# A change to a kernel

A Trainium2 kernel in raw Bass. Each change is traced through the code before it is run; then its result is given, and at the end why.

## The inputs

From the reference program:

~~~python
D_MODEL = 1024
BATCH = 1
SEQ = 512
DEPTH = 2
N_A_LAYERS = DEPTH // 2
N_B_LAYERS = DEPTH - N_A_LAYERS
EPS = 1e-5
N_MOD = 9
D_FF = 2816
FFN_HALF = 0.5
SSM_EXPAND = 2
D_INNER = SSM_EXPAND * D_MODEL
SSM_HEADDIM = 64
SSM_HEADS = D_INNER // SSM_HEADDIM
SSM_GROUPS = 8
SSM_STATE = 128
CONV_WIDTH = 4
CHUNK = 128
CONV_DIM = D_INNER + 2 * SSM_GROUPS * SSM_STATE
IN_PROJ_DIM = D_INNER + CONV_DIM + SSM_HEADS
ATT_HEADS = 16
KV_HEADS = 4
HEAD_DIM = 64
WINDOW = 128
kernel_name = "yoco_mamba2_swa_sink_macaron_adaln"
_drawn_inputs = setup_inputs
def setup_inputs(seed: int = 0) -> dict:
    key = jax.random.key(seed)
    ks = jax.random.split(key, 32)
    f32 = jnp.float32
    nrm = lambda k, shape, s: jax.random.normal(k, shape, f32) * s
    D = D_MODEL
    dt0 = jnp.exp(jax.random.uniform(ks[10], (N_A_LAYERS, SSM_HEADS), f32,
                                     np.log(1e-3), np.log(1e-1)))
    dt_bias = dt0 + jnp.log(-jnp.expm1(-dt0))
    return {
        "x": nrm(ks[0], (BATCH, SEQ, D), 1.0),
        "c": nrm(ks[1], (BATCH, D), 1.0),
        "ffn_norm_w": 1.0 + nrm(ks[2], (DEPTH, 2, D), 0.02),
        "ffn_w_gu": nrm(ks[3], (DEPTH, 2, D, 2 * D_FF), D ** -0.5),
        "ffn_w_down": nrm(ks[4], (DEPTH, 2, D_FF, D), D_FF ** -0.5),
        "mod_w": nrm(ks[5], (DEPTH, D, N_MOD * D), 0.5 * D ** -0.5),
        "mod_b": nrm(ks[6], (DEPTH, N_MOD * D), 0.02),
        "mix_norm_w": 1.0 + nrm(ks[7], (DEPTH, D), 0.02),
        "ssm_w_in": nrm(ks[8], (N_A_LAYERS, D, IN_PROJ_DIM), D ** -0.5),
        "ssm_conv_w": nrm(ks[9], (N_A_LAYERS, CONV_WIDTH, CONV_DIM), CONV_WIDTH ** -0.5),
        "ssm_conv_b": nrm(ks[11], (N_A_LAYERS, CONV_DIM), 0.02),
        "ssm_dt_bias": dt_bias,
        "ssm_a_log": jnp.log(jax.random.uniform(ks[12], (N_A_LAYERS, SSM_HEADS), f32, 1.0, 16.0)),
        "ssm_d": 1.0 + nrm(ks[13], (N_A_LAYERS, SSM_HEADS), 0.1),
        "ssm_norm_w": 1.0 + nrm(ks[14], (N_A_LAYERS, D_INNER), 0.02),
        "ssm_w_out": nrm(ks[15], (N_A_LAYERS, D_INNER, D), D_INNER ** -0.5),
        "kv_norm_w": 1.0 + nrm(ks[16], (D,), 0.02),
        "kv_mod_w": nrm(ks[17], (D, 2 * D), 0.5 * D ** -0.5),
        "kv_mod_b": nrm(ks[18], (2 * D,), 0.02),
        "w_kv": nrm(ks[19], (D, 2 * KV_HEADS * HEAD_DIM), D ** -0.5),
        "b_kv": nrm(ks[20], (2 * KV_HEADS * HEAD_DIM,), 0.02),
        "attn_w_q": nrm(ks[21], (N_B_LAYERS, D, ATT_HEADS * HEAD_DIM), D ** -0.5),
        "attn_b_q": nrm(ks[22], (N_B_LAYERS, ATT_HEADS * HEAD_DIM), 0.02),
        "attn_sinks": nrm(ks[23], (N_B_LAYERS, ATT_HEADS), 0.5),
        "attn_w_o": nrm(ks[24], (N_B_LAYERS, ATT_HEADS * HEAD_DIM, D), (ATT_HEADS * HEAD_DIM) ** -0.5),
        "attn_b_o": nrm(ks[25], (N_B_LAYERS, D), 0.02),
        "final_norm_w": 1.0 + nrm(ks[26], (D,), 0.02),
    }
def setup_inputs(seed=0):
    import zlib
    import numpy as np
    out = dict(_drawn_inputs(seed))
    spreads = {}
    factors = {'ffn_norm_w': 8.0,
     'mix_norm_w': 6.58,
     'ssm_conv_b': 21.217,
     'ssm_d': 200.0,
     'ssm_norm_w': 26.613,
     'kv_norm_w': 21.356,
     'kv_mod_b': 8.0,
     'b_kv': 64.0,
     'attn_b_q': 8.0,
     'attn_sinks': 200.0,
     'attn_b_o': 64.0,
     'final_norm_w': 23.397}
    for name, (base, spread) in spreads.items():
        noise = np.random.default_rng([zlib.crc32(name.encode()), seed]).standard_normal(out[name].shape)
        drawn = base * np.exp(spread * noise) if base else spread * noise
        out[name] = __import__('jax').numpy.asarray(drawn.astype(out[name].dtype))
    for name, factor in factors.items():
        out[name] = (out[name] * factor).astype(out[name].dtype)
    return out
~~~

## The kernel

This version passes the check below. Parts that the changes do not touch are left out, as marked.

~~~python
from contextlib import ExitStack
import concourse.bass as bass
from concourse import mybir
F32 = mybir.dt.float32
F32R = mybir.dt.float32r
ALU = mybir.AluOpType
ACT = mybir.ActivationFunctionType
AX = mybir.AxisListType
P = 128
D = 1024
T = 512
DT = D // P
FF = 2816
FT = FF // P
# ... lines 15 to 20 left out
RING = 4
ONE = 1
SLAB = 8 * P
GU_SLABS = 2 * FT
DOWN_SPJ = 3
# ... lines 26 to 32 left out
S_IN = S_FFN0 + FFN_SLABS
# ... lines 34 to 56 left out
SSM_CONV = GROUPS * 4 * 5
NSSM = SSM_CONV + 16 + 16
NROWS_S = 2 * HEADS
NROWS_A = KV * HDIM + QH
FIRST_LINE = 1248
BLOCKED_FROM = {0: 4, 1: 4, 2: 2, 3: 3}
# ... lines 63 to 75 stand in the diff
        def sem(name):
            return ctx.enter_context(nc.semaphore(name))
        def sb(stack, name, shape, dt=F32):
            return stack.enter_context(nc.sbuf_tensor(name, shape, dt))
        ones = sb(ctx, "ones", [P, P])
        eps = sb(ctx, "eps", [P, 1])
# ... lines 82 to 84 left out
        scale_col = sb(ctx, "scale_col", [P, DT])
        gate_col = sb(ctx, "gate_col", [P, DT])
        att_rows = sb(ctx, "att_rows", [P, NROWS_A])
        ones_r = sb(ctx, "ones_r", [P, P], F32R)
        sb(ctx, "to_line", [P, FIRST_LINE - (2 * P + 8 + 24 + NCOLS + 6 + NMOD * DT + 2 * DT + NROWS_A)])
        with ExitStack() as s:
# ... lines 91 to 96 stand in the diff
        w_lo_sb = sb(ctx, "w_lo_sb", [P, RING, SLAB], F32R)
        tmp = sb(ctx, "tmp", [P, 2, T])
        with ExitStack() as s:
            up_parts = sb(s, "up_parts", [P, 4, H])
            side_parts = sb(s, "side_parts", [P, 2, 2, H])
        sumsq = sb(ctx, "sumsq", [P, T])
        rstd = sb(ctx, "rstd", [P, T])
# ... lines 104 to 106 left out
        with ExitStack() as s:
            mod_raw = sb(s, "mod_raw", [P, 2, D])
            a_hi = sb(s, "a_hi", [P, FT, T], F32R)
            a_lo = sb(s, "a_lo", [P, FT, T], F32R)
# ... lines 111 to 130 left out
                after = sb(r, "after", [P, P])
# ... lines 132 to 148 left out
            k_all = sb(s, "k_all", [P, 2, T])
# ... lines 150 to 165 left out
        bank = [ctx.enter_context(nc.psum_tensor(f"bank{i}", [P, T], F32)) for i in range(8)]
        raw_loaded = [sem(f"raw_loaded{i}") for i in range(RING)]
        w_hi, w_lo, slab_used = sem("w_hi"), sem("w_lo"), sem("slab_used")
# ... lines 169 to 179 left out
        col_step = sem("col_step")
        half_done = sem("half_done")
        ss_step, sq_ready, x_ready, stat_done, rs_step = (
            sem("ss_step"), sem("sq_ready"), sem("x_ready"), sem("stat_done"), sem("rs_step"))
        t_ready, h_hi_ready, h_lo_ready = sem("t_ready"), sem("h_hi_ready"), sem("h_lo_ready")
        silu_done, a_ready, a_hi_ready, a_lo_ready = (
# ... lines 186 to 191 stand in the diff
        x_rows = nc.dram_tensor("x_rows", (P, DT * T), F32, kind="Internal").ap()
        block = ctx.enter_context(nc.Block())
        def load_slab(sp, n, slot):
            sp.wait_ge(w_lo, n - RING + 1)
            sp.dma_start(raw[:, slot, :], w_stream[n]).then_inc(raw_loaded[slot], 16)
        def prep_hi(act, b4, l, width=SLAB):
            s = l % RING
            act.wait_ge(raw_loaded[s], 16 * (b4 + l // RING) + 16)
            act.wait_ge(slab_used, 4 * b4 + l + 1)
            nc.scalar.activation(w_hi_sb[:, s, 0:width], raw[:, s, 0:width], ACT.Copy).then_inc(w_hi, 1)
        def prep_lo(dve, b4, l, width=SLAB):
            s = l % RING
            dve.wait_ge(w_hi, 4 * b4 + l + 1)
            nc.vector.tensor_tensor(w_lo_sb[:, s, 0:width], raw[:, s, 0:width], w_hi_sb[:, s, 0:width],
                                    ALU.subtract).then_inc(w_lo, 1)
        def product3(ps, s_hi, s_lo, m_hi, m_lo, start, stop):
            nc.tensor.matmul(ps, s_hi, m_hi, start=start, stop=False)
            nc.tensor.matmul(ps, s_hi, m_lo, start=False, stop=False)
            return nc.tensor.matmul(ps, s_lo, m_hi, start=False, stop=stop)
        def use_slab(pe, b4, l, ps, m_hi, m_lo, k0=0, tiles=8, ktiles=8, ready=None):
            s = l % RING
            pe.wait_ge(w_lo, 4 * b4 + l + 1)
# ... lines 214 to 219 left out
            mm.then_inc(slab_used, 1)
        half = (slice(0, T // 2), slice(T // 2, T))
# ... lines 222 to 231 left out
        def use_pair_half(pe, b4, l, banks, m_hi, m_lo, hf, ready=None, stat=None):
            for k in range(8):
# ... lines 234 to 238 left out
                for q in range(2):
                    s = l + q
                    if k == 0:
                        pe.wait_ge(w_lo, 4 * b4 + s + 1)
                    mm = product3(banks[q][:, half[hf]], w_hi_sb[:, s, w], w_lo_sb[:, s, w],
                                  m_hi[:, k, half[hf]], m_lo[:, k, half[hf]], k == 0, k == 7)
                    if k == 7 and hf == 1:
                        mm.then_inc(slab_used, 1)
        def use_pair(pe, b4, l, banks, m_hi, m_lo, ready=None):
            for k in range(8):
# ... lines 249 to 251 left out
                for q in range(2):
                    s = (l + q) % RING
                    if k == 0:
                        pe.wait_ge(w_lo, 4 * b4 + l + q + 1)
# ... lines 256 to 272 left out
        def load_mod(sp, m, slot, first=False):
# ... lines 274 to 276 left out
        def square(act, st, j):
            act.wait_ge(x_ready, x_before(st) + j + 1)
            nc.scalar.activation(tmp[:, 0, :], x[:, j, :], ACT.Square).then_inc(sq_ready, 1)
# ... lines 280 to 285 left out
        def clear_sum(dve):
            nc.vector.memset(sumsq[:, :], 0.0)
            nc.vector.memset(tmp[:, 0, :], 0.0).then_inc(ss_step, 1)
        def add_square(dve, st, j):
            dve.wait_ge(sq_ready, ONE + x_before(st) + j)
            dve.wait_ge(ss_step, ss_before(st) + j + 1)
            nc.vector.tensor_tensor(sumsq[:, :], sumsq[:, :], tmp[:, 0, :], ALU.add).then_inc(ss_step, 1)
# ... lines 293 to 302 left out
        def rstd_scalar(act, st, hf=None):
            at = slice(0, T) if hf is None else half[hf]
# ... lines 305 to 316 left out
        def norm_vector(dve, st, hs, sh, hi, lo, hf=None, between=None):
            at = slice(0, T) if hf is None else half[hf]
# ... lines 319 to 335 left out
        def norm_scalar(act, hs, sh, hi, hf=None, between=None):
            at = slice(0, T) if hf is None else half[hf]
# ... lines 338 to 408 left out
        def turn_over_scalar(act, st, hs, sh, hi, n1, late=False):
# ... lines 410 to 426 left out
        def turn_over_vector(dve, st, hs, sh, hi, lo, n1, gate, late=False):
            def between(j):
                if j == 2 and late:
                    prep_lo(dve, n1 // 4, 1)
                if j == 2 and st == PAIR:
                    dve.wait_ge(slab_used, RING + n1 - 1)
                    pair_update_half(dve, 1)
                if j == 4:
                    dve.wait_ge(slab_used, RING + n1)
# ... lines 436 to 440 left out
        def pair_update_half(dve, hf):
            j = DT - 2
            nc.vector.scalar_tensor_tensor(x[:, j, half[hf]], bank[4][:, half[hf]], mod[:, M_GMB, j:j + 1],
                                           x[:, j, half[hf]], ALU.mult, ALU.add).then_inc(x_ready, 1)
        def update_half(dve, ps, gate, hf):
            nc.vector.scalar_tensor_tensor(x[:, DT - 1, half[hf]], ps[:, half[hf]], gate, x[:, DT - 1, half[hf]],
                                           ALU.mult, ALU.add).then_inc(x_ready, 1)
        def widths(l, spj):
            return 6 * P if spj == DOWN_SPJ and l % spj == spj - 1 else SLAB
        def last_tile_tensor(pe, n, spj, ps, m_hi, m_lo, ktiles, st, stat_after):
            for hf in range(2):
                for s in range(spj):
                    r = (n + s) % RING
                    if hf == 0:
                        pe.wait_ge(w_lo, n + s + 1)
                    for k in range(8 * s, min(8 * s + 8, ktiles)):
                        w = slice((k - 8 * s) * P, (k - 8 * s + 1) * P)
                        mm = product3(ps[hf][:, half[hf]], w_hi_sb[:, r, w], w_lo_sb[:, r, w],
                                      m_hi[:, k, half[hf]], m_lo[:, k, half[hf]], k == 0, k == ktiles - 1)
                        if hf == 1 and k == stat_after:
                            stat_tensor(pe, st, 0)
                    if hf == 1:
# ... lines 463 to 470 stand in the diff
                    use_slab(pe, n0 // 4, j * spj + s, bank[4 + j % 2][:, :], m_hi, m_lo, 8 * s,
                             min(8, ktiles - 8 * s), ktiles, ready if j == 0 else None)
            if spj == 1:
                pe.wait_ge(x_ready, x_before(st) + DT - 2)
            last_tile_tensor(pe, n0 + spj * (DT - 1), spj, (bank[5], bank[7]), m_hi, m_lo, ktiles, st, stat_after)
        def log_exp_tables():
# ... lines 477 to 485 stand in the diff
                        continue
                    if j < DT - 1 or l < spj * j + RING:
                        prep_hi(act, n0 // 4, l, widths(l, spj))
                if j < DT - 1:
# ... lines 490 to 498 stand in the diff
                    if v is not None:
                        mod_block(dve, v, at + s)
                    l = j * spj + s + 2
                    if last and l >= DT * spj:
                        continue
                    if j < DT - 1 or l < spj * j + RING:
                        prep_lo(dve, n0 // 4, l, widths(l, spj))
                if v is not None:
                    for k in range(at + spj, 8 if j % 2 else 5):
                        mod_block(dve, v, k)
                    if j % 2 == 1:
                        mod_collect(dve, v)
                add_square(dve, st, j)
                if j < DT - 1:
                    dve.wait_ge(slab_used, RING + n0 + (j + 1) * spj)
                    nc.vector.scalar_tensor_tensor(x[:, j, :], bank[4 + j % 2][:, :], gate(j), x[:, j, :],
                                                   ALU.mult, ALU.add).then_inc(x_ready, 1)
                else:
                    dve.wait_ge(half_done, st)
                    update_half(dve, bank[5], gate(j), 0)
            if mod0 is not None:
                dve.wait_ge(mod_col, mod0 + MOD_DOWN)
# ... lines 521 to 538 left out
        def down_mod(mod0):
            return None if mod0 is None else mod0 + MOD_GU
# ... lines 541 to 543 left out
        def first_quad(pe):
            def pair_step(u, k):
                pe.wait_ge(h_lo_ready, k + 1)
                w = slice(k * P, (k + 1) * P)
                for l in range(2 * u, 2 * u + 2):
                    if k == 0:
                        pe.wait_ge(w_lo, l + 1)
                    mm = product3(bank[l][:, :], w_hi_sb[:, l, w], w_lo_sb[:, l, w], h_hi[:, k, :], h_lo[:, k, :],
                                  k == 0, k == 7)
                    if k == 7:
                        mm.then_inc(slab_used, 1)
# ... lines 555 to 601 left out
        def turns_of(k, mod0, halved):
            turns = []
            for i in range(FT // 2):
                at = i - int(halved)
# ... lines 606 to 608 left out
        def is_full(k, i):
            return i in BLOCKED_UP[k]
# ... lines 611 to 618 left out
        def blocked_tensor(pe, k, n0, i):
            n, start = n0 + 4 * i, i == BLOCKED_FROM[k]
            t0 = 4 * BLOCKED_FFN.index(k)
            def block(ps, at, slot, w_half, m_hi, m_lo):
                for q in range(4):
                    w = slice(w_half * HALF_SLAB + q * P, w_half * HALF_SLAB + (q + 1) * P)
                    mm = product3(ps[:, half[at]], w_hi_sb[:, slot, w], w_lo_sb[:, slot, w], m_hi[:, q, :], m_lo[:, q, :],
                                  q == 0, q == 3)
                return mm
            def tiles_of(u, m, start):
                p17, p26, p45, p3 = bank[4 * u:4 * u + 4]
# ... lines 630 to 705 left out
        def sum_s3(dve, k, n0, i, u):
# ... lines 707 to 709 left out
            a21 = raw[:, 2 * u, 0:HALF_SLAB]
            nc.vector.tensor_tensor(a21, a21, raw[:, 2 * u + 1, 0:HALF_SLAB], ALU.subtract).then_inc(s_sum, 1)
        def sum_q(dve, k, i, u):
# ... lines 713 to 715 left out
            a22 = raw[:, 2 * u, HALF_SLAB:SLAB]
            nc.vector.tensor_tensor(a22, a22, raw[:, 2 * u, 0:HALF_SLAB], ALU.subtract).then_inc(s_sum, 1)
        def sum_x(dve, k, i, u):
            dve.wait_ge(s_sum, 3 * blocked_before(k, i, u) + 2)
            a1 = raw[:, 2 * u + 1, :].rearrange("p (b w) -> p b w", b=2)
# ... lines 721 to 738 left out
        def token_hi(act, k, n):
            act.wait_ge(t_sum, 8 * BLOCKED_FFN.index(k) + (7, 6, 5, 8)[n])
            to, at = ((t2_hi, b22), (t3_hi, b12), (t1_hi, b11), (t4_hi, b21))[n]
            nc.scalar.activation(to, at, ACT.Copy).then_inc(t_hi_ready, 1)
        def token_lo(dve, k, n):
            dve.wait_ge(t_hi_ready, 4 * BLOCKED_FFN.index(k) + n + 1)
            to, at, hi = ((t2_lo, b22, t2_hi), (t3_lo, b12, t3_hi), (t1_lo, b11, t1_hi), (t4_lo, b21, t4_hi))[n]
            nc.vector.tensor_tensor(to, at, hi, ALU.subtract).then_inc(t_lo_ready, 1)
        def keep_first(act, k, i, u):
            act.wait_ge(part_done, 6 * blocked_before(k, i, u) + 1)
            if i > BLOCKED_FROM[k] and k < 2:
                act.wait_ge(a_lo_ready, ONE + FT * k + 2 * i - 1)
            elif i > BLOCKED_FROM[k] and same_before(k, i, u) >= 0:
                act.wait_ge(joined, 5 * same_before(k, i, u) + 1)
            nc.scalar.activation(side(k, u, 1), bank[4 * u][:, half[0]], ACT.Copy).then_inc(part_kept, 1)
        def join(dve, k, n0, i, u, n):
            m, parts = blocked_before(k, i, u), parts_of(u)
            p17, p26, p45, p3 = bank[4 * u:4 * u + 4]
            def pair_of(ps):
                return ps[:, :].rearrange("p (b t) -> p b t", b=2)
            def twice(part):
                return part.unsqueeze(1).broadcast_to([P, 2, H])
            if n == 0:
                dve.wait_ge(part_kept, m + 1)
                dve.wait_ge(part_done, 6 * m + 3)
                if u == 0 and is_full(k, i - 1):
                    dve.wait_ge(a_ready, ONE + FT * k + 2 * i)
                op = nc.vector.tensor_tensor(parts[:, 0:2, :], pair_of(p26), twice(side(k, u, 1)), ALU.add)
            elif n == 1:
                dve.wait_ge(part_done, 6 * m + 4)
                dve.wait_ge(joined, 5 * m + 1)
                op = nc.vector.tensor_tensor(side(k, u, 0), p17[:, half[1]], parts[:, 1, :], ALU.add)
            elif n == 2:
                dve.wait_ge(part_done, 6 * m + 6)
                dve.wait_ge(joined, 5 * m + 2)
# ... lines 774 to 776 left out
            else:
                dve.wait_ge(slab_used, RING + n0 + 4 * i + 2 * u + 2)
                dve.wait_ge(joined, 5 * m + 3)
                op = nc.vector.tensor_tensor(parts[:, 1, :], p3[:, half[0]], parts[:, 1, :], ALU.add)
            op.then_inc(joined, 1)
        def silu_parts(act, k, i):
            act.wait_ge(joined, 5 * blocked_before(k, i) + 5)
            nc.scalar.activation(gate_parts[:, :, :], gate_parts[:, :, :], ACT.Silu).then_inc(part_silu, 1)
        def times_up(dve, k, n0, i, u):
            dve.wait_ge(part_silu, gates_before(k, i) + 1)
            dve.wait_ge(slab_used, RING + n0 + 4 * i + 3 + u)
            nc.vector.tensor_tensor(up_parts[:, 2 * u:2 * u + 2, :], gate_parts[:, 2 * u:2 * u + 2, :],
                                    up_bank[u][:, :].rearrange("p (b t) -> p b t", b=2), ALU.mult).then_inc(a_ready, 1)
        def times_hi(act, k, i, u):
            f = 2 * i + u
            act.wait_ge(a_ready, ONE + FT * k + f + 1)
            nc.scalar.activation(a_hi[:, f, :].rearrange("p (b t) -> p b t", b=2), up_parts[:, 2 * u:2 * u + 2, :],
                                 ACT.Copy).then_inc(a_hi_ready, 1)
        def times_lo(dve, k, i, u):
            f = 2 * i + u
            dve.wait_ge(a_hi_ready, FT * k + f + 1)
            nc.vector.tensor_tensor(a_lo[:, f, :].rearrange("p (b t) -> p b t", b=2), up_parts[:, 2 * u:2 * u + 2, :],
                                    a_hi[:, f, :].rearrange("p (b t) -> p b t", b=2), ALU.subtract).then_inc(a_lo_ready, 1)
        def pair_times(dve, k, i):
            dve.wait_ge(part_silu, gates_before(k, i) + 1)
            dve.wait_ge(joined, 5 * blocked_before(k, i, 1) + 5)
            nc.vector.tensor_tensor(up_parts[:, :, :], up_parts[:, :, :], gate_parts[:, :, :], ALU.mult).then_inc(a_ready, 2)
        def pair_of_tiles(a, i):
            return a[:, 2 * i:2 * i + 2, :].rearrange("p a (b t) -> p (a b) t", b=2)
        def pair_hi(act, k, i):
            act.wait_ge(a_ready, ONE + FT * k + 2 * i + 2)
            nc.scalar.activation(pair_of_tiles(a_hi, i), up_parts[:, :, :], ACT.Copy).then_inc(a_hi_ready, 2)
        def pair_lo(dve, k, i):
            dve.wait_ge(a_hi_ready, FT * k + 2 * i + 2)
            nc.vector.tensor_tensor(pair_of_tiles(a_lo, i), up_parts[:, :, :], pair_of_tiles(a_hi, i),
                                    ALU.subtract).then_inc(a_lo_ready, 2)
        def blocked_scalar(act, k, n0, i):
            b4, start, more = n0 // RING + i, i == BLOCKED_FROM[k], is_blocked(k, i + 1)
            if not start:
                hi_x(act, k, n0, i, 0)
                if is_full(k, i - 1):
                    keep_first(act, k, i, 0)
# ... lines 819 to 827 stand in the diff
                nc.scalar.activation(a_hi[:, 2 * i - 1, :], tmp[:, 1, :], ACT.Copy).then_inc(a_hi_ready, 1)
                hi_x(act, k, n0, i, 0)
                token_hi(act, k, 3)
            if is_full(k, i):
                if not is_full(k, i - 1):
                    hi_a1(act, k, n0, i, 1)
                hi_a22(act, k, n0, i, 1)
# ... lines 835 to 842 left out
            act.wait_ge(part_done, 6 * blocked_before(k, i) + 4)
# ... lines 844 to 848 left out
            act.wait_ge(slab_used, RING + n0 + 4 * i + 2)
# ... lines 850 to 862 left out
        def blocked_vector(dve, k, n0, i, blocks):
            b4, start, more = n0 // RING + i, i == BLOCKED_FROM[k], is_blocked(k, i + 1)
            if start:
                dve.wait_ge(a_hi_ready, FT * k + 2 * i)
                nc.vector.tensor_tensor(a_lo[:, 2 * i - 1, :], tmp[:, 1, :], a_hi[:, 2 * i - 1, :],
                                        ALU.subtract).then_inc(a_lo_ready, 1)
# ... lines 869 to 944 left out
            else:
                prep_lo(dve, b4, 4)
                prep_lo(dve, b4, 5)
            blocks(2)
            times_up(dve, k, n0, i, 0)
            if more:
                lo_s(dve, k, n0, i + 1, 0)
            times_lo(dve, k, i, 0)
            blocks(3)
# ... lines 954 to 959 stand in the diff
                ready = lambda j: pe.wait_ge(h_lo_ready, h_before[hs] + j + 1)
                if first and k == 0:
                    first_quad(pe)
                    pe.wait_ge(a_ready, ONE + 1)
                    return
                if first:
                    for hf in range(2):
                        for u in range(2):
                            use_pair_half(pe, b4, 2 * u, bank[2 * u:2 * u + 2], h_hi, h_lo, hf,
                                          ready if u == 0 else None, st - 1 if hf == u == 0 else None)
                    pe.wait_ge(a_ready, ONE + FT * k + 1)
                    return
                for u in range(2):
                    use_pair(pe, b4, 2 * u, bank[2 * u:2 * u + 2], h_hi, h_lo, ready if u == 0 and not halved else None)
            if k in BLOCKED_FROM:
                for i, v, part, first in turns_of(k, mod0, halved):
                    if is_blocked(k, i):
                        blocked_tensor(pe, k, n0, i)
                        continue
                    if i == BLOCKED_TO:
                        pe.wait_ge(joined, 5 * blocked_before(k, i))
# ... lines 981 to 988 stand in the diff
                def preps(u):
                    prep_hi(act, b4, 2 * u + 2)
                    prep_hi(act, b4, 2 * u + 3)
                def leave(u, kept=False):
                    f = 2 * i + u
                    act.wait_ge(slab_used, RING + 4 * b4 + 2 * u + 1)
                    act.wait_ge(a_ready, ONE + FT * k + f)
                    nc.scalar.activation(tmp[:, 0, :], bank[2 * u][:, :], ACT.Silu).then_inc(silu_done, 1)
                    if kept:
                        return
                    act.wait_ge(a_ready, ONE + FT * k + f + 1)
                    nc.scalar.activation(a_hi[:, f, :], tmp[:, 1, :],
                                         ACT.Copy).then_inc(a_hi_ready, 1)
# ... lines 1002 to 1020 left out
            if k in BLOCKED_FROM:
                for i, v, part, first in turns_of(k, mod0, halved):
                    if is_blocked(k, i):
                        blocked_scalar(act, k, n0, i)
                    else:
                        turn(i, v, part, first)
            else:
# ... lines 1028 to 1034 stand in the diff
                b4 = n0 // 4 + i
                def blocks(u):
                    if v is not None:
                        for q in range(2):
                            mod_block(dve, v, 4 * part + 2 * u + q)
                def preps(u, with_blocks):
                    for q in range(2):
                        if with_blocks and v is not None:
                            mod_block(dve, v, 4 * part + 2 * u + q)
                        prep_lo(dve, b4, 2 * u + 2 + q)
                def leave(u, kept=False):
# ... lines 1046 to 1048 left out
                    dve.wait_ge(slab_used, RING + 4 * b4 + 2 * u + 2)
                    dve.wait_ge(a_lo_ready, ONE + FT * k + f)
                    nc.vector.tensor_tensor(tmp[:, 1, :], tmp[:, 0, :], bank[2 * u + 1][:, :],
                                            ALU.mult).then_inc(a_ready, 1)
                    if kept:
                        return
                    dve.wait_ge(a_hi_ready, FT * k + f + 1)
                    nc.vector.tensor_tensor(a_lo[:, f, :], tmp[:, 1, :], a_hi[:, f, :],
                                            ALU.subtract).then_inc(a_lo_ready, 1)
# ... lines 1058 to 1089 left out
            if k in BLOCKED_FROM:
                for i, v, part, first in turns_of(k, mod0, halved):
# ... lines 1092 to 1096 left out
                    turn(i, v, part, first)
            else:
                ffn_turns(dve, mod0, turn, halved)
            dve.wait_ge(mod_col, g + 1)
            nc.vector.tensor_scalar(gate_col[:, :], mod[:, g, :], 0.5, None, ALU.mult).then_inc(col_step, 1)
            dve.wait_ge(col_step, cols_before + 1)
            if between is not None:
# ... lines 1104 to 1110 stand in the diff
        z_read, conv_init, conv_step = sem("z_read"), sem("conv_init"), sem("conv_step")
        silu_x, silu_z = sem("silu_x"), sem("silu_z")
        from_mid_ready = sem("from_mid_ready")
        acs_ready, sums_turned, rows_ready, rows_stored = (
            sem("acs_ready"), sem("sums_turned"), sem("rows_ready"), sem("rows_stored"))
        ends_ready, ends_spread, cd_ready = sem("ends_ready"), sem("ends_spread"), sem("cd_ready")
# ... lines 1117 to 1158 left out
        def ssm_tensor(pe):
# ... lines 1160 to 1165 left out
            ready = lambda j: pe.wait_ge(h_lo_ready, h_before[1] + j + 1)
# ... lines 1167 to 1210 left out
            def group(g):
                pp = g % 2
                first, last = g == 0, g == last_group
                def slab(s, ready=None):
                    ps = bank[s % 2]
                    if first and s == 1:
                        ps = bank[7]
# ... lines 1218 to 1317 left out
        def ssm_scalar(act):
# ... lines 1319 to 1382 left out
            def group(g):
                pp = g % 2
                first, last = g == 0, g == last_group
# ... lines 1386 to 1461 left out
        def ssm_vector(dve):
# ... lines 1463 to 1537 left out
            def group(g):
                pp = g % 2
                first, last = g == 0, g == last_group
# ... lines 1541 to 1646 left out
        def kv_tensor(pe):
            n4 = S_KV // 4
            ready = lambda j: pe.wait_ge(h_lo_ready, h_before[3] + j + 1)
# ... lines 1650 to 1694 left out
        def att_tensor(pe):
            n4 = S_Q // 4
            ready = lambda j: pe.wait_ge(h_lo_ready, h_before[5] + j + 1)
# ... lines 1698 to 1814 left out
            for hf in range(2):
                for j in (DT - 2, DT - 1):
# ... lines 1817 to 1821 left out
                    ps = bank[(4, (5, 7)[hf])[j - (DT - 2)]][:, half[hf]]
# ... lines 1823 to 1986 left out
        def _(sp):
# ... lines 1988 to 2052 left out
            def slabs(n0, n1):
                whole = (n1 - n0) // RING
# ... lines 2055 to 2063 left out
            for n in range(S_IN + 6, S_OUT + RING):
                load_slab(sp, n, n % RING)
                at = n - S_IN
# ... lines 2067 to 2182 left out
        def _(dve):
# ... lines 2184 to 2187 left out
            gate = gate_col[:, DT - 1:DT]
# ... lines 2189 to 2204 left out
            for hf in range(2):
                dve.wait_ge(rs_step, rs_before(6) + 2 * hf + 2)
                for j in range(DT):
                    nc.vector.scalar_tensor_tensor(x[:, j, half[hf]], x[:, j, half[hf]], cols[:, w + j:w + j + 1],
                                                   rstd[:, half[hf]], ALU.mult, ALU.mult).then_inc(out_ready, 1)
                    if hf == 0 and j == 3:
                        dve.wait_ge(slab_used, RING + SLABS)
                        update_half(dve, bank[7], gate, 1)
        @block.tensor
        def _(pe):
            pe.wait_ge(slab_used, RING)
# ... lines 2216 to 2232 left out
def lay_out(i):
    import numpy as np
    def tiles(w):
        kt, nt = w.shape[0] // P, w.shape[1] // P
        return np.ascontiguousarray(w.reshape(kt, P, nt, P).transpose(2, 1, 0, 3)).reshape(nt, P, kt * P)
    def cut(w, per):
        n, _, width = w.shape
        full = np.zeros((n, P, per * SLAB), w.dtype)
        full[:, :, :width] = w
        return full.reshape(n, P, per, SLAB).transpose(0, 2, 1, 3).reshape(n * per, P, SLAB)
    def ffn(layer, half):
        gu = i["ffn_w_gu"][layer, half]
        pairs = np.stack([tiles(gu[:, :FF]), tiles(gu[:, FF:])], 1).reshape(FT // 2, 4, P, SLAB)
        if 2 * layer + half in BLOCKED_FROM:
# ... lines 2247 to 2253 stand in the diff
    z, xbc = tiles(w_in[:, :DIN]), tiles(w_in[:, DIN:DIN + DIN + 2 * GROUPS * P])
    def group_order(t, g):
        return [t[2 * g], t[2 * g + 1], t[16 + g], t[24 + g]]
    order = group_order(xbc, 0)
    for g in range(GROUPS):
        order += [z[2 * g], z[2 * g + 1]]
# ... lines 2260 to 2303 left out
~~~

## The check

Each version is built for the chip and then run in the instruction-level simulator with its race detector on. The run must end, and the outputs must be finite and agree with the reference within bounds. A version can fail by a data race, a semaphore race, a deadlock, NaN or inf, wrong values, a read of memory that it has not written, or a refusal by the build. The simulator fills memory that was never written with NaN and refuses most reads of bytes that still belong to an earlier tile.

## Change 1, to the kernel above

~~~diff
--- before.py
+++ after.py
@@ -63,13 +63,17 @@
 BLOCKED_TO = FT // 2 - 1
 BLOCKED_FFN = sorted(BLOCKED_FROM)
 BLOCKED_UP = {0: (), 1: (), 2: (3, 4, 5, 6, 7, 8), 3: (4, 5, 6, 7, 8)}
+DOWN_FFN = (2, 3)
+DOWN_PAIRS = 3
+DOWN_PLAIN = 6 * P
 H = T // 2
 HALF_SLAB = SLAB // 2
 def gates_before(k, i):
     return sum(BLOCKED_TO - BLOCKED_FROM[q] for q in BLOCKED_FFN if q < k) + i - BLOCKED_FROM[k]
 def blocked_before(k, i, u=0):
     ups = sum(len(BLOCKED_UP[q]) for q in BLOCKED_FFN if q < k) + sum(1 for j in BLOCKED_UP[k] if j < i)
-    return gates_before(k, i) + ups + u
+    downs = DOWN_PAIRS * sum(1 for q in DOWN_FFN if q < k)
+    return gates_before(k, i) + ups + downs + u
 def trunk(nc, w_stream, w_mod, w_first, w_dt, x_in, c_in, c_32_in, cols_in, ssm_cols_in, ssm_rows_in, att_rows_in, out):
     ctx = ExitStack()
     with ctx:
@@ -91,6 +95,8 @@
             t_lo = sb(s, "t_lo", [P, DT, T], F32R)
         x = sb(ctx, "x_trunk", [P, DT, T])
         h_hi = sb(ctx, "h_hi", [P, DT, T], F32R)
+        with ExitStack() as s:
+            whole = sb(s, "whole", [P, DT, T])
         h_lo = sb(ctx, "h_lo", [P, DT, T], F32R)
         raw = sb(ctx, "raw", [P, RING, SLAB])
         w_hi_sb = sb(ctx, "w_hi_sb", [P, RING, SLAB], F32R)
@@ -186,6 +192,8 @@
             sem("silu_done"), sem("a_ready"), sem("a_hi_ready"), sem("a_lo_ready"))
         out_ready, out_stored = sem("out_ready"), sem("out_stored")
         x_put, x_back = sem("x_put"), sem("x_back")
+        whole_sum, u_hi_ready, u_lo_ready, plain_added = (
+            sem("whole_sum"), sem("u_hi_ready"), sem("u_lo_ready"), sem("plain_added"))
         t_sum, t_hi_ready, t_lo_ready = sem("t_sum"), sem("t_hi_ready"), sem("t_lo_ready")
         s_sum, s_hi, s_lo = sem("s_sum"), sem("s_hi"), sem("s_lo")
         part_done, part_kept, joined, part_silu = sem("part_done"), sem("part_kept"), sem("joined"), sem("part_silu")
@@ -463,8 +471,8 @@
                         mm.then_inc(slab_used, 1)
                 if hf == 0:
                     mm.then_inc(half_done, 1)
-        def project_tensor(pe, n0, ktiles, spj, m_hi, m_lo, ready, st, stat_after):
-            for j in range(DT - 1):
+        def project_tensor(pe, n0, ktiles, spj, m_hi, m_lo, ready, st, stat_after, j0=0):
+            for j in range(j0, DT - 1):
                 if spj == 1 and j > 1:
                     pe.wait_ge(x_ready, x_before(st) + j - 1)
                 for s in range(spj):
@@ -477,9 +485,10 @@
             nc.scalar.preload_act_table_set("natural_log_exp_and_others")
         def silu_tables():
             nc.scalar.preload_act_table_set("silu_and_others")
-        def project_scalar(act, n0, spj, st, last=False):
-            log_exp_tables()
-            for j in range(DT):
+        def project_scalar(act, n0, spj, st, last=False, j0=0):
+            if j0 == 0:
+                log_exp_tables()
+            for j in range(j0, DT):
                 for s in range(spj):
                     l = j * spj + s + 2
                     if last and l >= DT * spj:
@@ -490,9 +499,10 @@
                     square(act, st, j)
                 else:
                     square_half(act, st, 0)
-        def project_vector(dve, n0, spj, gate, st, last=False, mod0=None):
-            clear_sum(dve)
-            for j in range(DT):
+        def project_vector(dve, n0, spj, gate, st, last=False, mod0=None, j0=0):
+            if j0 == 0:
+                clear_sum(dve)
+            for j in range(j0, DT):
                 v = None if mod0 is None else mod0 + j // 2
                 at = 5 * (j % 2)
                 for s in range(spj):
@@ -819,9 +829,13 @@
                     if is_full(k, i):
                         hi_a1(act, k, n0, i, 1)
                     pair_hi(act, k, i - 1)
+                elif k < 2 and i - 1 == BLOCKED_FROM[k]:
+                    keep_first(act, k, i, 0)
+                    times_hi(act, k, i - 1, 1)
                 else:
                     times_hi(act, k, i - 1, 1)
-            if start or not is_full(k, i - 1):
+                    keep_first(act, k, i, 0)
+            else:
                 keep_first(act, k, i, 0)
             if start:
                 act.wait_ge(a_ready, ONE + FT * k + 2 * i)
@@ -954,6 +968,180 @@
             if not more:
                 times_up(dve, k, n0, i, 1)
                 times_lo(dve, k, i, 1)
+        w11, w12, w21, w22 = (whole[:, 0:4, half[0]], whole[:, 0:4, half[1]], whole[:, 4:8, half[0]],
+                              whole[:, 4:8, half[1]])
+        down_parts = side_parts[:, :, :, :].rearrange("p u n t -> p (u n) t")
+        down_side = tmp[:, 1, :].rearrange("p (b t) -> p b t", b=2)
+        def quarter(of, b, t):
+            return of[:, 4 * b:4 * b + 4, half[t]]
+        def down_before(k, v):
+            return blocked_before(k, BLOCKED_TO) + v
+        def down_j0(k):
+            return 2 * DOWN_PAIRS if k in DOWN_FFN else 0
+        def down_tensor(pe, k, n0, v):
+            n, m, u0 = n0 + 6 * v, down_before(k, v), 4 * DOWN_FFN.index(k)
+            p17, p26, p45, p3 = bank[0:4]
+            for t in range(2):
+                for q in range(2):
+                    l = n + 2 * t + q
+                    pe.wait_ge(w_lo, l + 1)
+                    for f in range(8 + 8 * q, FT if q else 16):
+                        if v == t == 0:
+                            pe.wait_ge(a_lo_ready, ONE + FT * k + f + 1)
+                        w = slice((f - 8 - 8 * q) * P, (f - 7 - 8 * q) * P)
+                        mm = product3(bank[4 + t][:, :], w_hi_sb[:, l % RING, w], w_lo_sb[:, l % RING, w],
+                                      a_hi[:, f, :], a_lo[:, f, :], f == 8, f == FT - 1)
+                    mm.then_inc(slab_used, 1)
+            def block(ps, at, slot, w_half, m_hi, m_lo):
+                r = (n + slot) % RING
+                for q in range(4):
+                    w = slice(w_half * HALF_SLAB + q * P, w_half * HALF_SLAB + (q + 1) * P)
+                    mm = product3(ps[:, half[at]], w_hi_sb[:, r, w], w_lo_sb[:, r, w], m_hi[:, q, :], m_lo[:, q, :],
+                                  q == 0, q == 3)
+                return mm
+            pe.wait_ge(s_lo, 2 * m + 1)
+            pe.wait_ge(joined, 5 * m)
+            block(p17, 0, 0, 0, quarter(a_hi, 0, 0), quarter(a_lo, 0, 0)).then_inc(part_done, 1)
+            block(p26, 0, 0, 1, quarter(a_hi, 1, 0), quarter(a_lo, 1, 0)).then_inc(part_done, 1)
+            pe.wait_ge(w_lo, n + 5)
+            pe.wait_ge(u_lo_ready, u0 + 1)
+            block(p26, 1, 2, 1, quarter(h_hi, 1, 1), quarter(h_lo, 1, 1)).then_inc(part_done, 1)
+            pe.wait_ge(part_kept, m + 1)
+            pe.wait_ge(u_lo_ready, u0 + 2)
+            block(p17, 1, 2, 0, quarter(h_hi, 0, 1), quarter(h_lo, 0, 1)).then_inc(part_done, 1)
+            pe.wait_ge(w_lo, n + 6)
+            pe.wait_ge(u_lo_ready, u0 + 3)
+            block(p45, 1, 3, 0, quarter(h_hi, 0, 0), quarter(h_lo, 0, 0)).then_inc(part_done, 1)
+            pe.wait_ge(s_lo, 2 * m + 2)
+            pe.wait_ge(u_lo_ready, u0 + 4)
+            block(p45, 0, 1, 0, quarter(h_hi, 1, 0), quarter(h_lo, 1, 0)).then_inc(part_done, 1)
+            block(p3, 0, 3, 1, quarter(a_hi, 1, 1), quarter(a_lo, 1, 1)).then_inc(slab_used, 2)
+        def down_whole(dve, k, n0):
+            u0 = 8 * DOWN_FFN.index(k)
+            dve.wait_ge(slab_used, RING + n0)
+            for q in range(0, DT, 2):
+                nc.vector.tensor_tensor(whole[:, q:q + 2, :], a_hi[:, q:q + 2, :], a_lo[:, q:q + 2, :],
+                                        ALU.add).then_inc(whole_sum, 1)
+            dve.wait_ge(whole_sum, u0 + 4)
+            nc.vector.tensor_tensor(w11, w12, w11, ALU.subtract).then_inc(whole_sum, 1)
+            dve.wait_ge(whole_sum, u0 + 5)
+            nc.vector.tensor_tensor(w12, w12, w22, ALU.add).then_inc(whole_sum, 1)
+            dve.wait_ge(whole_sum, u0 + 6)
+            nc.vector.tensor_tensor(w22, w22, w11, ALU.add).then_inc(whole_sum, 1)
+            dve.wait_ge(whole_sum, u0 + 7)
+            nc.vector.tensor_tensor(w21, w21, w22, ALU.subtract).then_inc(whole_sum, 1)
+        def down_token_hi(act, k, q):
+            act.wait_ge(whole_sum, 8 * DOWN_FFN.index(k) + (7, 6, 5, 8)[q])
+            at = ((1, 1), (0, 1), (0, 0), (1, 0))[q]
+            nc.scalar.activation(quarter(h_hi, *at), quarter(whole, *at), ACT.Copy).then_inc(u_hi_ready, 1)
+        def down_token_lo(dve, k, q):
+            dve.wait_ge(u_hi_ready, 4 * DOWN_FFN.index(k) + q + 1)
+            at = ((1, 1), (0, 1), (0, 0), (1, 0))[q]
+            nc.vector.tensor_tensor(quarter(h_lo, *at), quarter(whole, *at), quarter(h_hi, *at),
+                                    ALU.subtract).then_inc(u_lo_ready, 1)
+        def down_scalar(act, k, n0, st, v):
+            n, m, j = n0 + 6 * v, down_before(k, v), 2 * v
+            a2, a1 = raw[:, n % RING, :], raw[:, (n + 1) % RING, :]
+            prep_hi(act, n0 // RING, 6 * v + 2)
+            prep_hi(act, n0 // RING, 6 * v + 3, DOWN_PLAIN)
+            act.wait_ge(raw_loaded[(n + 5) % RING], 16 * ((n + 5) // RING) + 16)
+            act.wait_ge(slab_used, RING + n + 1)
+            nc.scalar.activation(w_hi_sb[:, n % RING, :], a1, ACT.Copy).then_inc(s_hi, 1)
+            act.wait_ge(raw_loaded[(n + 4) % RING], 16 * ((n + 4) // RING) + 16)
+            act.wait_ge(slab_used, RING + n + 2)
+            nc.scalar.activation(w_hi_sb[:, (n + 1) % RING, 0:HALF_SLAB], a2[:, HALF_SLAB:SLAB],
+                                 ACT.Copy).then_inc(s_hi, 1)
+            if v == 0:
+                for q in range(4):
+                    down_token_hi(act, k, q)
+            act.wait_ge(s_sum, 3 * m + 2)
+            act.wait_ge(slab_used, RING + n + 3)
+            nc.scalar.activation(w_hi_sb[:, (n + 2) % RING, :], a2, ACT.Copy).then_inc(w_hi, 1)
+            act.wait_ge(s_sum, 3 * m + 3)
+            act.wait_ge(slab_used, RING + n + 4)
+            nc.scalar.activation(w_hi_sb[:, (n + 3) % RING, :], a1, ACT.Copy).then_inc(w_hi, 1)
+            act.wait_ge(part_done, 6 * m + 1)
+            if v:
+                act.wait_ge(joined, 5 * m)
+            nc.scalar.activation(down_side[:, 1, :], bank[0][:, half[0]], ACT.Copy).then_inc(part_kept, 1)
+            act.wait_ge(part_done, 6 * m + 4)
+            prep_hi(act, n0 // RING, 6 * v + 6)
+            act.wait_ge(slab_used, RING + n + 6)
+            prep_hi(act, n0 // RING, 6 * v + 7, DOWN_PLAIN if v < DOWN_PAIRS - 1 else SLAB)
+            square(act, st, j)
+            square(act, st, j + 1)
+        def down_vector(dve, k, n0, st, gate, v):
+            n, m, j = n0 + 6 * v, down_before(k, v), 2 * v
+            a2, a1 = raw[:, n % RING, :], raw[:, (n + 1) % RING, :]
+            a21, a22 = a2[:, 0:HALF_SLAB], a2[:, HALF_SLAB:SLAB]
+            p17, p26, p45, p3 = bank[0:4]
+            def plain(t):
+                dve.wait_ge(slab_used, RING + n + 2 * t + 2)
+                nc.vector.scalar_tensor_tensor(x[:, j + t, :], bank[4 + t][:, :], gate(j + t), x[:, j + t, :],
+                                               ALU.mult, ALU.add).then_inc(plain_added, 1)
+            def blocked(t):
+                add_square(dve, st, j + t)
+                dve.wait_ge(plain_added, 2 * (DOWN_PAIRS * DOWN_FFN.index(k) + v) + t + 1)
+                dve.wait_ge(joined, 5 * m + 5)
+                nc.vector.scalar_tensor_tensor(x[:, j + t, :].rearrange("p (b t) -> p b t", b=2),
+                                               down_parts[:, 2 * t:2 * t + 2, :], gate(j + t),
+                                               x[:, j + t, :].rearrange("p (b t) -> p b t", b=2),
+                                               ALU.mult, ALU.add).then_inc(x_ready, 1)
+            def pair_of(ps):
+                return ps[:, :].rearrange("p (b t) -> p b t", b=2)
+            def twice(part):
+                return part.unsqueeze(1).broadcast_to([P, 2, H])
+            prep_lo(dve, n0 // RING, 6 * v + 2)
+            prep_lo(dve, n0 // RING, 6 * v + 3, DOWN_PLAIN)
+            if v == 0:
+                down_whole(dve, k, n0)
+            dve.wait_ge(raw_loaded[(n + 4) % RING], 16 * ((n + 4) // RING) + 16)
+            dve.wait_ge(raw_loaded[(n + 5) % RING], 16 * ((n + 5) // RING) + 16)
+            nc.vector.tensor_tensor(a21, a21, a1[:, 0:HALF_SLAB], ALU.subtract).then_inc(s_sum, 1)
+            dve.wait_ge(s_hi, 2 * m + 1)
+            nc.vector.tensor_tensor(w_lo_sb[:, n % RING, :], a1, w_hi_sb[:, n % RING, :], ALU.subtract).then_inc(s_lo, 1)
+            plain(0)
+            dve.wait_ge(s_hi, 2 * m + 2)
+            nc.vector.tensor_tensor(w_lo_sb[:, (n + 1) % RING, 0:HALF_SLAB], a22,
+                                    w_hi_sb[:, (n + 1) % RING, 0:HALF_SLAB], ALU.subtract).then_inc(s_lo, 1)
+            dve.wait_ge(s_lo, 2 * m + 2)
+            dve.wait_ge(s_sum, 3 * m + 1)
+            nc.vector.tensor_tensor(a22, a22, a21, ALU.subtract).then_inc(s_sum, 1)
+            if v == 0:
+                down_token_lo(dve, k, 0)
+            dve.wait_ge(s_sum, 3 * m + 2)
+            a1_pair = a1.rearrange("p (b w) -> p b w", b=2)
+            nc.vector.tensor_tensor(a1_pair, a1_pair, a22.unsqueeze(1).broadcast_to([P, 2, HALF_SLAB]),
+                                    ALU.subtract).then_inc(s_sum, 1)
+            dve.wait_ge(w_hi, n + 5)
+            nc.vector.tensor_tensor(w_lo_sb[:, (n + 2) % RING, :], a2, w_hi_sb[:, (n + 2) % RING, :],
+                                    ALU.subtract).then_inc(w_lo, 1)
+            if v == 0:
+                for q in range(1, 4):
+                    down_token_lo(dve, k, q)
+            plain(1)
+            dve.wait_ge(w_hi, n + 6)
+            nc.vector.tensor_tensor(w_lo_sb[:, (n + 3) % RING, :], a1, w_hi_sb[:, (n + 3) % RING, :],
+                                    ALU.subtract).then_inc(w_lo, 1)
+            dve.wait_ge(part_kept, m + 1)
+            dve.wait_ge(part_done, 6 * m + 3)
+            nc.vector.tensor_tensor(down_parts[:, 0:2, :], pair_of(p26), twice(down_side[:, 1, :]),
+                                    ALU.add).then_inc(joined, 1)
+            dve.wait_ge(part_done, 6 * m + 4)
+            dve.wait_ge(joined, 5 * m + 1)
+            nc.vector.tensor_tensor(down_side[:, 0, :], p17[:, half[1]], down_parts[:, 1, :], ALU.add).then_inc(joined, 1)
+            prep_lo(dve, n0 // RING, 6 * v + 6)
+            dve.wait_ge(part_done, 6 * m + 6)
+            dve.wait_ge(joined, 5 * m + 2)
+            nc.vector.tensor_tensor(down_parts[:, 1, :], p45[:, half[1]], down_parts[:, 1, :], ALU.add).then_inc(joined, 1)
+            nc.vector.tensor_tensor(down_parts[:, 2:4, :], pair_of(p45), twice(down_side[:, 0, :]),
+                                    ALU.add).then_inc(joined, 1)
+            dve.wait_ge(slab_used, RING + n + 6)
+            dve.wait_ge(joined, 5 * m + 3)
+            nc.vector.tensor_tensor(down_parts[:, 1, :], p3[:, half[0]], down_parts[:, 1, :], ALU.add).then_inc(joined, 1)
+            prep_lo(dve, n0 // RING, 6 * v + 7, DOWN_PLAIN if v < DOWN_PAIRS - 1 else SLAB)
+            blocked(0)
+            blocked(1)
         def ffn_tensor(pe, k, n0, hs, st, mod0=None, halved=False):
             def turn(i, v, part, first=False):
                 b4 = n0 // 4 + i
@@ -981,8 +1169,11 @@
                     turn(i, v, part, first)
             else:
                 ffn_turns(pe, mod0, turn, halved)
+            if k in DOWN_FFN:
+                for v in range(DOWN_PAIRS):
+                    down_tensor(pe, k, n0 + GU_SLABS, v)
             project_tensor(pe, n0 + GU_SLABS, FT, DOWN_SPJ, a_hi, a_lo,
-                           lambda f: pe.wait_ge(a_lo_ready, ONE + FT * k + f + 1), st, 3)
+                           lambda f: pe.wait_ge(a_lo_ready, ONE + FT * k + f + 1), st, 3, down_j0(k))
         def ffn_scalar(act, k, n0, st, mod0=None, halved=False, last=False, between=None):
             def turn(i, v, part, first=False):
                 b4 = n0 // 4 + i
@@ -1028,7 +1219,11 @@
                 ffn_turns(act, mod0, turn, halved)
             if between is not None:
                 between()
-            project_scalar(act, n0 + GU_SLABS, DOWN_SPJ, st, last)
+            if k in DOWN_FFN:
+                log_exp_tables()
+                for v in range(DOWN_PAIRS):
+                    down_scalar(act, k, n0 + GU_SLABS, st, v)
+            project_scalar(act, n0 + GU_SLABS, DOWN_SPJ, st, last, down_j0(k))
         def ffn_vector(dve, k, n0, g, st, mod0, cols_before, halved=False, last=False, between=None):
             silu_before = FT * k - sum(2 * (BLOCKED_TO - BLOCKED_FROM[q]) for q in BLOCKED_FFN if q < k)
             def turn(i, v, part, first=False):
@@ -1104,7 +1299,12 @@
                 between()
             if k in BLOCKED_FROM:
                 dve.wait_ge(x_back, 32 * (BLOCKED_FFN.index(k) + 1))
-            project_vector(dve, n0 + GU_SLABS, DOWN_SPJ, lambda j: gate_col[:, j:j + 1], st, last, down_mod(mod0))
+            if k in DOWN_FFN:
+                clear_sum(dve)
+                for v in range(DOWN_PAIRS):
+                    down_vector(dve, k, n0 + GU_SLABS, st, lambda j: gate_col[:, j:j + 1], v)
+            project_vector(dve, n0 + GU_SLABS, DOWN_SPJ, lambda j: gate_col[:, j:j + 1], st, last, down_mod(mod0),
+                           down_j0(k))
         wdt_split, dtp_done, soft_act, soft_dve, dec_done = (
             sem("wdt_split"), sem("dtp_done"), sem("soft_act"), sem("soft_dve"), sem("dec_done"))
         ssm_consts = sem("ssm_consts")
@@ -2247,7 +2447,11 @@
             for turn in range(BLOCKED_FROM[2 * layer + half], BLOCKED_TO):
                 pairs[turn] = pairs[turn, [2, 0, 3, 1] if turn in BLOCKED_UP[2 * layer + half] else [2, 0, 1, 3]]
         pairs = pairs.reshape(GU_SLABS, P, SLAB)
-        return [pairs, cut(tiles(i["ffn_w_down"][layer, half]), DOWN_SPJ)]
+        down = cut(tiles(i["ffn_w_down"][layer, half]), DOWN_SPJ)
+        if 2 * layer + half in DOWN_FFN:
+            for v in range(DOWN_PAIRS):
+                down[6 * v:6 * v + 6] = down[[6 * v + q for q in (1, 2, 4, 5, 3, 0)]]
+        return [pairs, down]
     def columns(v):
         return v.reshape(-1, P).T
     w_in = i["ssm_w_in"][0]
~~~

### Trace

1. The hunks in order.
   - Constants: `DOWN_FFN`, `DOWN_PAIRS`, `DOWN_PLAIN`; `blocked_before` gains `downs`.
   - `whole` [P, DT, T] goes in a closed stack before `h_lo`.
   - Four new semaphores.
   - `j0` in the three `project_*` functions.
   - `blocked_scalar`: `keep_first` moves ahead of `times_hi` for k < 2 at one turn.
   - New `down_*` functions: banks 0-5, `h_hi`/`h_lo`, `side_parts`, `tmp[:, 1]`, `raw`, the weight slots.
   - Calls in `ffn_tensor`, `ffn_scalar`, `ffn_vector`.
   - `lay_out` permutes down slabs.

2. Space and aliasing. `whole` is 8*512*4 = 16384 bytes, and its stack closes before `h_lo` of 16384 bytes. They share the same bytes and nothing grows. Does writing `whole` destroy a live `h_lo`? `down_whole` waits `slab_used >= RING + n0`, with n0 the first down slab, so every gate/up slab has been consumed. That wait closes the question.

3. Token sums. The four adds of two tiles bring `whole_sum` to u0+4. Then w11=B12-B11 (5), w12=B12+B22 (6), w22=B22+w11 (7), w21=B21-w22 (8), each waiting for the one before. `down_token_hi` waits 7, 6, 5, 8 for (1,1), (0,1), (0,0), (1,0). `down_token_lo` overwrites the same quarter of `whole` in place, after `u_hi_ready`. Is w22 overwritten before w21 reads it? Both are Vector instructions, the read is issued first, and Vector's own `dve.wait_ge(s_lo, 2 * m + 2)`, on an increment of a Vector subtraction issued after that read, stands before the first `down_token_lo`. The last gate/up turn's wait `a_lo_ready, ONE + FT * k + f` at f=21 covers tiles 0-7 of `a_lo`.

4. Weight order. `[1,2,4,5,3,0]` gives slab n = tile j k8-15, n+1 = j k16-21, n+2 and n+3 the same for j+1, n+4 = j+1 k0-7 (a2), n+5 = j k0-7 (a1). Raw slots (n+4)%4 = n%4 and (n+1)%4 match. The tensor loop takes f 8..15 and then 16..21, with column (f-8-8q), which matches. Fancy indexing copies before the assignment. The narrow slabs n+1 and n+3 use `DOWN_PLAIN`; the full-width preparation of slab 1 at v=0 reads only zero padding.

5. Algebra. a21'=A21-A11; a22'=A22-A21+A11; a1'=(A21-A22, A12-A11+A21-A22). The products are P1=A11·B11, P2=A12·B21, P6=a22'·w22, P7=a21'·w12, P5=(A21-A22)·w11, P4=A22·w21, P3=a1'second·B22. P1+P2 is C11. P1+P6+P5+P3 reduces to A11·B12+A12·B22. P1+P6+P7 = A22(B22+B12-B11)+A21·B11; adding P4 gives A21·B11+A22·B21, and adding P5 gives A21·B12+A22·B22. The joins place these in parts 0, 1, 2, 3. Block 7 reads the original `quarter(a_hi, 1, 1)`, as P3 requires.

6. Semaphore counts. Each v adds 6 to `part_done`, 5 to `joined`, 2 to `s_hi`, 2 to `s_lo`, 3 to `s_sum`, 1 to `part_kept`. For k=3, `downs`=3 accounts for the three of k=2. `slab_used` gains 4 from plain slabs and 2 from `p3`, six per v. `w_hi` and `w_lo` go n+3, n+4, n+5, n+6, then n+7, n+8 through `prep 6v+6, 6v+7`.

7. Weight slots, v=0, n%4=0. a1 hi enters slot 0 after `RING + n + 1`; a22 enters slot 1 after n+2; a2' enters slot 2 after n+3; a1' enters slot 3 after n+4. Does `prep_hi 6v+6` overwrite a2' early, since its own wait only asks for `RING+n+3`? `part_done, 6 * m + 4` precedes it, and blocks 3 and 4 are PE's only readers of a2' in slot 2. `prep 6v+7` has `RING + n + 6` in front. For the next v, slot 0 is prepared under `slab_used >= RING+n+5`, reached only at the double increment. v=1 starts at slot 2 and v=2 at slot 0 again, with the same distances.

8. Raw slots. Slab n+8 loads over a2 after `w_lo >= n+5`. That increment follows the a2' subtraction, which is issued after `a1_pair` has read a22; Scalar's read is covered by `w_hi, n + 5`. Slab n+9 waits for n+6. In-place a1 is changed after `s_hi` 2m+1 and 2m+2, so Scalar has finished the originals.

9. PSUM. Bank 0 half 1 is written after `part_kept, m + 1`. Bank 1 is read after `part_done` 6m+3, bank 2 after 6m+6, bank 3 after `slab_used` n+6. A second `start` in a bank clears bits but not data, and the earlier half is already complete. Banks 4 and 5 for v+1: PE waits `w_lo` n+7, whose Vector instruction follows `plain(0)` and `plain(1)`. Banks 0-3 for v+1 wait `joined, 5 * m`. At v=0, `a_lo_ready` through f=21 covers the last turn's readers.

10. Deadlock, v=0. PE plain needs `w_lo` up to n+4, from the opening preparations. Scalar's a1 needs slab n used; DVE's `plain(0)` needs n+2; both are supplied. Block 4 waits for `part_kept`, which Scalar reaches after `w_hi` n+6; that needs `s_sum` 3m+3 and slab n+3 used, neither depending on block 4. Block 5 needs `w_lo` n+6, which DVE issues before its first join. `prep_lo 6v+6` needs only block 4. No cycle appears.

11. x and squares. `plain_added` is 2*(3*idx+v)+t+1 and orders the second update of x. `blocked(t)` keeps `add_square` before `x_ready`, so `square` overwrites `tmp[:, 0]` after its reader. `tmp[:, 1]` as `down_side` is free after `a_lo_ready` 22, and for v > 0 after `joined, 5 * m`. `side_parts` lies outside the 4096 bytes of `sumsq` and `rstd`; what lines 104-106 place there is left out.

12. Handover to j0=6. v=2 prepares slabs 18 and 19 at full width, and the loop continues at l=20. Bank 4 for j=6 follows `plain(0)` through `w_lo` 19. Skipped mod blocks would matter if `mod0` were set for k=2 or 3; those calls are left out.

13. `keep_first` moved, k < 2, i=5. It waits for part_done 6m+1 and `a_lo_ready ONE+FT*k+9`, which means f=8. Could it need f=9, now behind it on Scalar? The count asks only for f=8, and `lo_s(i + 1, 0)` was issued in turn 4 ahead of `times_lo(4, 0)`. No printed line makes that first product depend on f=9.

14. Operands. Each join has one PSUM input; GpSimd and DMA touch no PSUM; `h_hi` and `h_lo` are written as F32R. These are legal.

15. Weighing. No fault was found on the printed lines. The riskiest new access is `prep_hi 6v+6` into the slot holding a2', closed by `act.wait_ge(part_done, 6 * m + 4)`. The remaining risk lies in the omitted lines: the bytes under `side_parts`, and the `mod0` arguments. The forecast is a pass.

Verdict before the run: it passes the check (chance of passing: 82 in 100).

### Result

The version passed the check. It also gave the right result on a Trainium2 chip.

## Why change 1 passed

A near version read memory that it had not written, or went out of bounds:

~~~text
RuntimeError: Attempt to read data for sbuf tensor k_all (id: 67) accessed memory that's potentially conflicting with
  - mod_raw (line 83, 
~~~

From that version to this one:

~~~diff
--- before.py
+++ after.py
@@ -971,6 +971,6 @@
         w11, w12, w21, w22 = (whole[:, 0:4, half[0]], whole[:, 0:4, half[1]], whole[:, 4:8, half[0]],
                               whole[:, 4:8, half[1]])
-        down_parts = mod_raw[:, 0, :].rearrange("p (b t) -> p b t", b=4)
-        down_side = mod_raw[:, 1, 0:T].rearrange("p (b t) -> p b t", b=2)
+        down_parts = side_parts[:, :, :, :].rearrange("p u n t -> p (u n) t")
+        down_side = tmp[:, 1, :].rearrange("p (b t) -> p b t", b=2)
         def quarter(of, b, t):
             return of[:, 4 * b:4 * b + 4, half[t]]
~~~

The easiest break is the home of the join results. `down_parts` and `down_side` need scratch that is idle during the down products of FFN 2 and 3 and holds nothing needed later.

The near version put both in `mod_raw`. Its message says that a read of `k_all` touched memory conflicting with `mod_raw`, so the simulator saw these two tensors share bytes. `k_all` is [P, 2, T], 4096 bytes per partition; `mod_raw` is 8192. The message names no writing instruction. Likely the FFN 2 joins wrote `mod_raw` after the keys were made and before attention read them.

This version uses `down_parts = side_parts[:, :, :, :].rearrange("p u n t -> p (u n) t")`, four parts of 256 elements, and `down_side = tmp[:, 1, :].rearrange("p (b t) -> p b t", b=2)`. Neither is a view of `mod_raw`; whether the bytes of `side_parts` past `rstd` reach it depends on lines 104-106, which are left out. `square` writes only `tmp[:, 0, :]`. For v > 0, `act.wait_ge(joined, 5 * m)` protects `down_side`. `up_parts` is 4096 bytes, exactly covered by `sumsq` and `rstd`, so `side_parts` lies beyond the running sum.

The deciding rule comes from the message: the simulator refuses most reads of a tensor where a write through an overlapping tensor has replaced its data.

The trace in hindsight. The forecast was right. Step 11 decided it: `tmp[:, 1]` is free after `a_lo_ready` 22, and `side_parts` lies outside the 4096 bytes of `sumsq` and `rstd`. Recounted: `RING + n + 3` in step 7, `w_lo` n+5 and n+6 in step 8, slab 20 in step 12, the products in step 5.

The trace never considered keys living across FFN 2, the hazard the near version met. Steps 11 and 12 left open the tensors of lines 104-106 and the `mod0` arguments; the pass settles both for the simulator run, and the chip gave the right result.

To carry over. When a change gives an existing buffer a new use as scratch, list the tensors that share its bytes and check that none holds data across the new phase, as the keys in `k_all` likely do across an FFN here.
